# Write-back of split weight blocks to DRAM: moved to the sync queue and deferred behind later weight fetches

A Trainium2 kernel in Tile, reviewed for correctness before it was run.

## The reference

~~~python
import math
import jax, jax.numpy as jnp
from jax import lax
import numpy as np
D_MODEL = 1024
BATCH = 1
SEQ = 2048
DEPTH = 1
DEC_BATCH = 8
DEC_SEQ = 1
PAST_LEN = 16384
PAGE_SIZE = 128
D_MIX = D_MODEL
D_RET = D_MIX // 2
D_LRU = D_MIX - D_RET
N_RET_HEADS = 4
RET_HEAD_DIM = D_RET // N_RET_HEADS
N_LRU_BLOCKS = 8
LRU_BLOCK = D_LRU // N_LRU_BLOCKS
CONV_LRU = 4
CONV_FFN = 3
D_FF = ((8 * D_MODEL // 3 + 127) // 128) * 128
CHUNK = 128
ROPE_BASE = 10000.0
LRU_C = 8.0
EPS = 1e-6
N_MOD = 6
D_PROJ = 4 * D_RET + 2 * D_LRU
kernel_name = "hybrid_retention_rglru_convffn_step"
def rmsnorm(x, g):
    x32 = x.astype(jnp.float32)
    r = x32 * lax.rsqrt(jnp.mean(x32 * x32, axis=-1, keepdims=True) + EPS)
    return (r * g.astype(jnp.float32)).astype(x.dtype)
def rotary(t, pos):
    d = t.shape[-1]
    inv_freq = ROPE_BASE ** (-jnp.arange(0, d, 2, dtype=jnp.float32) / d)
    ang = pos[:, None] * inv_freq[None, :]
    cos, sin = jnp.cos(ang), jnp.sin(ang)
    t1, t2 = t[..., : d // 2], t[..., d // 2:]
    return jnp.concatenate([t1 * cos - t2 * sin, t1 * sin + t2 * cos], axis=-1)
def causal_dwconv(x, buf, w, b):
    K = w.shape[0]
    T = x.shape[1]
    xp = jnp.concatenate([buf.astype(x.dtype), x], axis=1)
    out = b + sum(xp[:, k:k + T] * w[k] for k in range(K))
    return out, xp[:, T:]
def retention(q, k, v, s0):
    B, H, T, d = q.shape
    C = math.gcd(CHUNK, T)
    n = T // C
    log_g = jnp.log(1.0 - 2.0 ** (-5.0 - jnp.arange(H, dtype=jnp.float32)))
    idx = jnp.arange(C, dtype=jnp.float32)
    diff = idx[:, None] - idx[None, :]
    dmask = jnp.where(diff[None] >= 0, jnp.exp(jnp.maximum(diff, 0.0)[None] * log_g[:, None, None]), 0.0)
    q_decay = jnp.exp((idx[None] + 1.0) * log_g[:, None])
    k_decay = jnp.exp((C - 1.0 - idx[None]) * log_g[:, None])
    chunk_decay = jnp.exp(C * log_g)
    def to_chunks(t):
        return t.reshape(B, H, n, C, d).transpose(2, 0, 1, 3, 4)
    def step(s, xs):
        qc, kc, vc = xs
        scores = jnp.einsum('bhid,bhjd->bhij', qc, kc) * dmask
        o = (jnp.einsum('bhij,bhjv->bhiv', scores, vc)
             + jnp.einsum('bhid,bhdv->bhiv', qc * q_decay[None, :, :, None], s))
        s_new = (s * chunk_decay[None, :, None, None]
                 + jnp.einsum('bhjd,bhjv->bhdv', kc * k_decay[None, :, :, None], vc))
        return s_new, o
    s_last, o = lax.scan(step, s0.astype(jnp.float32), (to_chunks(q), to_chunks(k), to_chunks(v)))
    o = o.transpose(1, 2, 0, 3, 4).reshape(B, H, T, d)
    return o, s_last
def rg_lru(x, h0, pos, w_r, b_r, w_i, b_i, lam):
    B, T, W = x.shape
    x32 = x.astype(jnp.float32)
    xb = x32.reshape(B, T, N_LRU_BLOCKS, LRU_BLOCK)
    r = jax.nn.sigmoid(jnp.einsum('btnd,nde->btne', xb, w_r.astype(jnp.float32)).reshape(B, T, W) + b_r)
    i = jax.nn.sigmoid(jnp.einsum('btnd,nde->btne', xb, w_i.astype(jnp.float32)).reshape(B, T, W) + b_i)
    log_a = -LRU_C * r * jax.nn.softplus(-lam.astype(jnp.float32))
    a = jnp.exp(log_a)
    mult = jnp.sqrt(-jnp.expm1(2.0 * log_a))
    mult = jnp.where((pos == 0)[None, :, None], 1.0, mult)
    bterm = mult * i * x32
    def combine(l, rr):
        a1, b1 = l
        a2, b2 = rr
        return a1 * a2, a2 * b1 + b2
    a_cum, b_cum = lax.associative_scan(combine, (a, bterm), axis=1)
    h = a_cum * h0.astype(jnp.float32)[:, None, :] + b_cum
    return h, h[:, -1]
def hybrid_layer(x, c, pos0, s_ret, s_h, s_conv_lru, s_conv_ffn,
                 w_ada, b_ada, g_mix, w_in, conv_lru_w, conv_lru_b, w_r, b_r, w_i, b_i, lam,
                 w_out, g_ffn, w_up_conv, w_up_gate, conv_ffn_w, conv_ffn_b, w_down):
    B, T, D = x.shape
    pos = pos0 + jnp.arange(T, dtype=jnp.float32)
    mod = (jax.nn.silu(c) @ w_ada + b_ada).reshape(B, N_MOD, D)[:, :, None, :]
    shift_m, scale_m, gate_m, shift_f, scale_f, gate_f = [mod[:, j] for j in range(N_MOD)]
    h = rmsnorm(x, g_mix) * (1.0 + scale_m) + shift_m
    proj = h @ w_in
    offs = np.cumsum([D_RET, D_RET, D_RET, D_RET, D_LRU])
    q, k, v, g_ret, x_lru, g_lru = jnp.split(proj, offs, axis=-1)
    def heads(t):
        return t.reshape(B, T, N_RET_HEADS, RET_HEAD_DIM).transpose(0, 2, 1, 3).astype(jnp.float32)
    qh = rotary(heads(q), pos)
    kh = rotary(heads(k), pos) * (RET_HEAD_DIM ** -0.5)
    vh = heads(v)
    o, s_ret_new = retention(qh, kh, vh, s_ret)
    mu = jnp.mean(o, axis=-1, keepdims=True)
    var = jnp.mean((o - mu) ** 2, axis=-1, keepdims=True)
    o = ((o - mu) * lax.rsqrt(var + EPS)).transpose(0, 2, 1, 3).reshape(B, T, D_RET)
    ret_out = (jax.nn.silu(g_ret.astype(jnp.float32)) * o).astype(x.dtype)
    xc, s_conv_lru_new = causal_dwconv(x_lru, s_conv_lru, conv_lru_w, conv_lru_b)
    hl, s_h_new = rg_lru(xc, s_h, pos, w_r, b_r, w_i, b_i, lam)
    lru_out = (hl * jax.nn.gelu(g_lru.astype(jnp.float32))).astype(x.dtype)
    mix = jnp.concatenate([ret_out, lru_out], axis=-1) @ w_out
    x = x + gate_m * mix
    h = rmsnorm(x, g_ffn) * (1.0 + scale_f) + shift_f
    u = h @ w_up_conv
    gv = h @ w_up_gate
    uc, s_conv_ffn_new = causal_dwconv(u, s_conv_ffn, conv_ffn_w, conv_ffn_b)
    f = (jax.nn.gelu(uc) * gv) @ w_down
    x = x + gate_f * f
    return x, s_ret_new, s_h_new, s_conv_lru_new, s_conv_ffn_new
def setup_inputs(seed: int = 0) -> dict:
    key = jax.random.key(seed)
    ks = jax.random.split(key, 40)
    f32 = jnp.float32
    nrm = lambda k, shape, s: jax.random.normal(k, shape, f32) * s
    L = DEPTH
    u = jax.random.uniform(ks[20], (L, D_LRU), f32, 0.9, 0.999)
    sa = u ** (1.0 / LRU_C)
    lam = jnp.log(sa) - jnp.log1p(-sa)
    return {
        "x_prompt": nrm(ks[0], (BATCH, SEQ, D_MODEL), 1.0),
        "x_sample": nrm(ks[1], (DEC_BATCH, DEC_SEQ, D_MODEL), 1.0),
        "c_prompt": nrm(ks[2], (BATCH, D_MODEL), 1.0),
        "c_sample": nrm(ks[3], (DEC_BATCH, D_MODEL), 1.0),
        "state_ret": nrm(ks[4], (L, DEC_BATCH, N_RET_HEADS, RET_HEAD_DIM, RET_HEAD_DIM), 0.5),
        "state_lru_h": nrm(ks[5], (L, DEC_BATCH, D_LRU), 0.5),
        "state_lru_conv": nrm(ks[6], (L, DEC_BATCH, CONV_LRU - 1, D_LRU), 1.0),
        "state_ffn_conv": nrm(ks[7], (L, DEC_BATCH, CONV_FFN - 1, D_FF), 1.0),
        "w_ada": nrm(ks[8], (L, D_MODEL, N_MOD * D_MODEL), 0.3 * D_MODEL ** -0.5),
        "b_ada": nrm(ks[9], (L, N_MOD * D_MODEL), 0.02),
        "g_mix": 1.0 + nrm(ks[10], (L, D_MODEL), 0.02),
        "w_in": nrm(ks[11], (L, D_MODEL, D_PROJ), D_MODEL ** -0.5),
        "conv_lru_w": nrm(ks[12], (L, CONV_LRU, D_LRU), CONV_LRU ** -0.5),
        "conv_lru_b": nrm(ks[13], (L, D_LRU), 0.02),
        "w_r": nrm(ks[14], (L, N_LRU_BLOCKS, LRU_BLOCK, LRU_BLOCK), LRU_BLOCK ** -0.5),
        "b_r": nrm(ks[15], (L, D_LRU), 0.02),
        "w_i": nrm(ks[16], (L, N_LRU_BLOCKS, LRU_BLOCK, LRU_BLOCK), LRU_BLOCK ** -0.5),
        "b_i": nrm(ks[17], (L, D_LRU), 0.02),
        "lam": lam,
        "w_out": nrm(ks[18], (L, D_MIX, D_MODEL), D_MIX ** -0.5),
        "g_ffn": 1.0 + nrm(ks[19], (L, D_MODEL), 0.02),
        "w_up_conv": nrm(ks[21], (L, D_MODEL, D_FF), D_MODEL ** -0.5),
        "w_up_gate": nrm(ks[22], (L, D_MODEL, D_FF), D_MODEL ** -0.5),
        "conv_ffn_w": nrm(ks[23], (L, CONV_FFN, D_FF), CONV_FFN ** -0.5),
        "conv_ffn_b": nrm(ks[24], (L, D_FF), 0.02),
        "w_down": nrm(ks[25], (L, D_FF, D_MODEL), D_FF ** -0.5),
        "g_final": 1.0 + nrm(ks[26], (D_MODEL,), 0.02),
    }
def reference(x_prompt, x_sample, c_prompt, c_sample, state_ret, state_lru_h, state_lru_conv,
              state_ffn_conv, w_ada, b_ada, g_mix, w_in, conv_lru_w, conv_lru_b, w_r, b_r, w_i,
              b_i, lam, w_out, g_ffn, w_up_conv, w_up_gate, conv_ffn_w, conv_ffn_b, w_down,
              g_final):
    yp, ys = x_prompt, x_sample
    ret_p, h_p, cl_p, cf_p = [], [], [], []
    ret_s, h_s, cl_s, cf_s = [], [], [], []
    for l in range(DEPTH):
        wts = (w_ada[l], b_ada[l], g_mix[l], w_in[l], conv_lru_w[l], conv_lru_b[l], w_r[l], b_r[l],
               w_i[l], b_i[l], lam[l], w_out[l], g_ffn[l], w_up_conv[l], w_up_gate[l],
               conv_ffn_w[l], conv_ffn_b[l], w_down[l])
        z_ret = jnp.zeros((BATCH, N_RET_HEADS, RET_HEAD_DIM, RET_HEAD_DIM), jnp.float32)
        z_h = jnp.zeros((BATCH, D_LRU), jnp.float32)
        z_cl = jnp.zeros((BATCH, CONV_LRU - 1, D_LRU), yp.dtype)
        z_cf = jnp.zeros((BATCH, CONV_FFN - 1, D_FF), yp.dtype)
        yp, sr, sh, scl, scf = hybrid_layer(yp, c_prompt, 0, z_ret, z_h, z_cl, z_cf, *wts)
        ret_p.append(sr); h_p.append(sh); cl_p.append(scl); cf_p.append(scf)
        ys, sr, sh, scl, scf = hybrid_layer(ys, c_sample, PAST_LEN, state_ret[l], state_lru_h[l],
                                            state_lru_conv[l], state_ffn_conv[l], *wts)
        ret_s.append(sr); h_s.append(sh); cl_s.append(scl); cf_s.append(scf)
    y_prompt = rmsnorm(yp, g_final)
    y_sample = rmsnorm(ys, g_final)
    return (y_prompt, y_sample,
            jnp.stack(ret_p), jnp.stack(h_p), jnp.stack(cl_p), jnp.stack(cf_p),
            jnp.stack(ret_s), jnp.stack(h_s), jnp.stack(cl_s), jnp.stack(cf_s))
_drawn_inputs = setup_inputs
def setup_inputs(seed=0):
    import zlib
    import numpy as np
    out = dict(_drawn_inputs(seed))
    spreads = {}
    factors = {'b_r': 8.0, 'b_i': 7.631, 'g_ffn': 2.688, 'conv_ffn_b': 8.0, 'g_final': 2.789}
    for name, (base, spread) in spreads.items():
        noise = np.random.default_rng([zlib.crc32(name.encode()), seed]).standard_normal(out[name].shape)
        drawn = base * np.exp(spread * noise) if base else spread * noise
        out[name] = __import__('jax').numpy.asarray(drawn.astype(out[name].dtype))
    for name, factor in factors.items():
        out[name] = (out[name] * factor).astype(out[name].dtype)
    return out
~~~

## The kernel before

This version passed the check below.

Parts that the change does not touch are left out, as marked.

~~~python
import math
from contextlib import ExitStack
import numpy as np
import concourse.bass as bass
import concourse.tile as tile
from concourse import mybir
from concourse._compat import with_exitstack
F32 = mybir.dt.float32
F32R = mybir.dt.float32r
BF16 = mybir.dt.bfloat16
AF = mybir.ActivationFunctionType
ALU = mybir.AluOpType
P = 128
D = 1024
KC = D // P
SEQ = 2048
NB = 8
PAST = 16384
H = 4
DFF = 2816
NFT = DFF // P
EPS = 1e-6
SCALE = P ** -0.5
LOOK, RAWS, RING = 4, 7, 8
HOW = "vmvmvmvm"
RATE = 0.25
WIDE, HASTE = 9, 200
SPLIT = (2, 5)
FIRST = 4
PM = 3
LAGB, LAG = 1, 2
GROUPS = [
# ... lines 33 to 36 left out
TMAX = max(n + s for _, n, s, _ in GROUPS)
BMAX = max(b - a for _, _, _, e in GROUPS for a, b in zip(e, e[1:]))
NCOL = SEQ + NB
LOG_G = np.log((1.0 - 2.0 ** (-5.0 - np.arange(H))).astype(np.float32)).astype(np.float64)
GAM = [float(np.exp(v)) for v in LOG_G]
PRODUCTS = {"P1": ("A11", "b11", "x", True), "P5": ("S1", "t1", "z", True), "P6": ("S2", "t2", "x", False),
            "P2": ("A12", "b21", "y", True), "P7": ("S3", "t3", "x", False), "P3": ("S4", "b22", "z", False),
            "P4": ("A22", "t4", "x", False)}
LEFT = {v[0] for v in PRODUCTS.values()}
# ... lines 46 to 49 left out
WIDTHS = sorted({w for gi in range(len(GROUPS)) for _, w in chunks_of(gi)}, reverse=True)
C_ID, C_TRI, C_MS, C_EP, C_QM, C_SP, C_KD = 0, 128, 256, 260, 264, 280, 292
NCST = C_KD + H * len(WIDTHS)
# ... lines 53 to 75 left out
def hybrid_step(ctx: ExitStack, tc: tile.TileContext, I, O):
    nc = tc.nc
    V, S, G, T = nc.vector, nc.scalar, nc.gpsimd, nc.tensor
    con = ctx.enter_context(tc.tile_pool(name="con", bufs=1))
    rp = ctx.enter_context(tc.tile_pool(name="r", bufs=3))
    wp = ctx.enter_context(tc.tile_pool(name="w", bufs=RING))
    xp = ctx.enter_context(tc.tile_pool(name="x", bufs=9))
    fp = ctx.enter_context(tc.tile_pool(name="f", bufs=12))
    tp = ctx.enter_context(tc.tile_pool(name="t", bufs=10))
    sp = ctx.enter_context(tc.tile_pool(name="s", bufs=3))
    dp = ctx.enter_context(tc.tile_pool(name="d", bufs=1, space=bass.MemoryType.DRAM))
    pm = ctx.enter_context(tc.tile_pool(name="pm", bufs=PM, space=bass.MemoryType.PSUM))
    pt = ctx.enter_context(tc.tile_pool(name="pt", bufs=8 - PM, space=bass.MemoryType.PSUM))
    def ctile(cols, name, dt=F32):
        return con.tile([P, cols], dt, tag=name, name=name)
    def ttile(name):
        return tp.tile([P, BMAX + 4], F32, tag="t", name=name)
    def psm(name):
        return pm.tile([P, 512], F32, tag="m", name=name)
    def pst(name):
        return pt.tile([P, 512], F32, tag="t", name=name)
    def slot(name, dt=F32):
        return xp.tile([P, 4, TMAX], dt, tag="x", name=name)
    def raw(name):
        return rp.tile([P, 1024], F32, tag="r", name=name)
    def rtiny(name):
        return sp.tile([P, P], F32R, tag="wide", name=name, bufs=WIDE)
    def tiny(cols, name):
        if cols == P:
            return sp.tile([P, P], F32, tag="wide", name=name, bufs=WIDE)
        return sp.tile([P, cols], F32, tag=name, name=name, bufs=1 if cols > 32 or name[:3] == "sp_" else None)
    def rows(src, pat, **kw):
        return src.rearrange(pat, **kw)
    crow = tiny(P, "c_rows")
    nc.sync.dma_start(out=crow[0:8, :], in_=rows(I["c_prompt"], "b (k c) -> (b k) c", c=P))
    nc.sync.dma_start(out=crow[8:72, :], in_=rows(I["c_sample"], "b (k c) -> (b k) c", c=P))
    cst = ctile(NCST, "cst")
    S.dma_start(out=cst, in_=I["cst"])
# ... lines 114 to 173 left out
        d_ = tiny(4, "sp_d")
        V.tensor_scalar(out=d_, in0=t_, scalar1=1.0, scalar2=None, op0=ALU.add)
        V.reciprocal(d_, d_)
        V.tensor_scalar(out=t_, in0=t_, scalar1=-1.0, scalar2=1.0, op0=ALU.mult, op1=ALU.add)
        V.tensor_tensor(out=t_, in0=t_, in1=d_, op=ALU.mult)
        for _ in range(4):
            V.tensor_tensor(out=t_, in0=t_, in1=t_, op=ALU.mult)
        V.tensor_scalar(out=d_, in0=t_, scalar1=2.0, scalar2=None, op0=ALU.add)
        V.reciprocal(d_, d_)
        V.tensor_tensor(out=t_, in0=t_, in1=d_, op=ALU.mult)
        w2_ = tiny(4, "sp_w")
        V.tensor_tensor(out=w2_, in0=t_, in1=t_, op=ALU.mult)
        V.memset(d_, 1.0 / 17.0)
        for n in (15, 13, 11, 9, 7, 5, 3, 1):
            V.tensor_tensor(out=d_, in0=d_, in1=w2_, op=ALU.mult)
            V.tensor_scalar(out=d_, in0=d_, scalar1=1.0 / n, scalar2=None, op0=ALU.add)
        V.tensor_tensor(out=d_, in0=d_, in1=t_, op=ALU.mult)
        V.tensor_scalar(out=y_, in0=lam, scalar1=-1.0, scalar2=0.0, op0=ALU.mult, op1=ALU.max)
        V.scalar_tensor_tensor(out=y_, in0=d_, scalar=2.0, in1=y_, op0=ALU.mult, op1=ALU.add)
        V.tensor_scalar(out=sp2, in0=y_, scalar1=2.0, scalar2=None, op0=ALU.mult)
    wri = ctile(8 * P, "wri")
    G.memset(wri, 0.0)
    wriv = wri.rearrange("p (g t c) -> p g t c", g=2, t=4)
    for gi, nm in enumerate(("w_r", "w_i")):
        src = I[nm][0].rearrange("(t u) d e -> u d t e", u=2)
        for u in range(2):
            nc.gpsimd.dma_start(out=wriv[64 * u:64 * u + 64, gi, :, 64 * u:64 * u + 64], in_=src[u])
    for i in range(1, len(stage)):
        if i % 2:
            two = ttile("rows")
        vrows.append(load_rows_dma(i, two[:, P * ((i - 1) % 2):P * ((i - 1) % 2) + P], nc.gpsimd))
    oc = ctile(300, "oc")
    V.memset(oc, 0.0)
    o_h = oc[:, 0:4]
    o_lc = oc[:, 4:16].rearrange("p (k t) -> p k t", t=4)
    o_hs = oc[:, 16:48].rearrange("p (b t) -> p b t", t=4)
    o_ls = oc[:, 48:80].rearrange("p (b t) -> p b t", t=4)
    o_fp = oc[:, 80:124].rearrange("p (j t) -> p j t", t=NFT)
    o_fs = oc[:, 124:300].rearrange("p (b t) -> p b t", t=NFT)
    mod = ctile(48 * 9, "mod")
    modv = mod.rearrange("p (j k b) -> p j k b", k=KC, b=9)
    units = {}
    split = {}
    once = set()
    pairs = {}
    def block():
        return wp.tile([P, 1024], F32R, tag="blk", name="wb")
    def rtile(name):
        return wp.tile([P, 512], F32, tag="raw", name=name, bufs=RAWS)
    def load_rows_of(kind, a, c):
        r_ = rtile("wr")
        nc.sync.dma_start(out=r_, in_=I[kind][0, a:a + P, c:c + 512])
        return r_
    def load_cols_of(kind, a, h):
        r_ = rtile("wr")
        nc.sync.dma_start(out=r_.rearrange("p (k c) -> p k c", c=P),
                          in_=I[kind][0, 512 * h:512 * h + 512, a:a + P].rearrange("(k p) c -> p k c", p=P))
        return r_
    def late(key):
        kind, a = key[0], key[1]
        if kind == "w_in":
            t = a // P
            return t % 4 == 3 or t >= 16 and t % 4 == 2 or t < 16 and t % 4 == 0
        return kind == "w_out" and a % 512 >= 2 * P
    def parts(key, w, src=None, lo_on=G):
        if src is None:
            nc.sync.dma_start(out=w.bitcast(F32), in_=split[key])
        else:
            S.activation(out=w[:, 0:512], in_=src, func=AF.Copy)
            lo_on.tensor_tensor(out=w[:, 512:1024], in0=src, in1=w[:, 0:512].bitcast(F32), op=ALU.subtract)
            nm = "_".join(str(v) for v in key)
            if late(key) and key not in once:
                once.add(key)
                return [w[:, 512 * i:512 * i + 512].rearrange("p (k c) -> p k c", c=P) for i in range(2)]
            split[key] = dp.tile([P, 1024], F32, tag=nm, name=nm)
            (nc.gpsimd if lo_on is G else nc.sync).dma_start(out=split[key], in_=w.bitcast(F32))
        return [w[:, 512 * i:512 * i + 512].rearrange("p (k c) -> p k c", c=P) for i in range(2)]
    def fetch(key, r_=None, lo_on=G):
        kind, a = key[0], key[1]
        if kind == "ada01":
            src = I["w_ada"][0, key[2] * P:(key[2] + 1) * P, 0:2 * D].rearrange(
                "p (j c) -> p j c", j=2)[:, :, a * 512:(a + 1) * 512]
            if isinstance(r_, tuple):
                for j in range(2):
                    nc.sync.dma_start(out=r_[j], in_=src[:, j])
            else:
                nc.sync.dma_start(out=r_.rearrange("p (j c) -> p j c", j=2), in_=src)
                r_ = (r_[:, 0:512], r_[:, 512:1024])
            units[key] = [h[:, c:c + 256] for h in r_ for c in (0, 256)]
        elif kind == "w_ada":
            r_ = [load_rows_of(kind, key[2] * P, a * D + 512 * h) for h in range(2)]
            units[key] = [r_[h][:, c:c + 256] for h in range(2) for c in (0, 256)]
        elif kind in ("w_down", "w_out"):
            units[key] = parts(key, block(), None if key in split else load_rows_of(kind, a, 512 * key[2]), lo_on)
        elif kind == "w_in":
            both = []
            for h in range(2):
                r_ = None if key + (h,) in split else load_cols_of(kind, a, h)
                both.append(parts(key + (h,), block(), r_, lo_on))
            units[key] = [(both[k // 4][0][:, k % 4, :], both[k // 4][1][:, k % 4, :]) for k in range(KC)]
        else:
            fetch_operand(key, lo_on)
    def fetch_operand(key, lo_on):
        kind, i, nm = key
        if key in split:
            units[key] = parts(key, block())
            return
        pr = pairs.setdefault((kind, i), {})
        def A(n):
            if n not in pr:
                pr[n] = load_cols_of(kind, P * (2 * i + int(n[1]) - 1), int(n[2]) - 1)
            return pr[n]
        def total(n, x, y, op):
            pr[n] = rtile("ws")
            V.tensor_tensor(out=pr[n], in0=x, in1=y, op=op)
        if nm == "S1":
            total("S1", A("A21"), A("A22"), ALU.add)
            total("S2", pr["S1"], A("A11"), ALU.subtract)
        elif nm == "S2":
            total("S4", A("A12"), pr["S2"], ALU.subtract)
        elif nm == "S3":
            total("S3", A("A11"), A("A21"), ALU.subtract)
        units[key] = parts(key, block(), A(nm) if nm[0] == "A" else pr[nm], lo_on)
        if (i == 1 or i == 2 and kind == "w_up_conv") and nm in ("A11", "A12"):
            del pr[nm]
    def mm3(out, wh, wl, xh, xl, first, last, more=False):
        T.matmul(out, wh, xh, start=first, stop=False, skip_group_check=more)
        T.matmul(out, wh, xl, start=False, stop=False, skip_group_check=more)
        T.matmul(out, wl, xh, start=False, stop=last, skip_group_check=more)
    ada_ps = {}
    def ada_mm(j, k):
        if k == 0:
            ada_ps[j] = pst("ada")
        ada_acc(ada_ps[j], units.pop(("w_ada", j, k)), k)
        if k == KC - 1:
            ada_finish([(j, 0)], ada_ps[j])
    def ada_first(u, k):
        if k == 0:
            ada_ps[u] = pst("ada")
        ada_acc(ada_ps[u], units.pop(("ada01", u, k)), k)
        if k == KC - 1:
            ada_finish([(0, 4 * u), (1, 4 * u)], ada_ps[u])
    def ada_acc(ps, quarters, k):
        for i, w in enumerate(quarters):
            T.matmul(ps[32 * i:32 * i + 32, 0:256], cT[:, 32 * k:32 * k + 32], w,
                     start=(k == 0), stop=(k == KC - 1))
    def ada_finish(parts, ps):
        sb = rp.tile([P, 256], F32, tag="junk", name="ada_sb", bufs=1)
# ... lines 322 to 338 left out
    def advance(lst):
        while lst:
            try:
                next(lst[0])
                return True
            except StopIteration:
                lst.pop(0)
        return False
    def urgent(gen, offset=HASTE):
        while True:
            with tc.high_priority(offset=offset):
                try:
                    next(gen)
# ... lines 352 to 354 left out
    def drain(*lists):
        for lst in lists:
            while advance(lst):
                pass
    Sret = [None] * H
    fs = ctile(64, "fs")
    fsv = fs.rearrange("p (k b) -> p k b", b=NB)
    def fsplit(src, n, name, home=None):
        if home is not None:
            hi, lo = home
        else:
            hi = fp.tile([P, BMAX], F32R, tag="f", name=name + "h")
            lo = fp.tile([P, BMAX], F32R, tag="f", name=name + "l")
        S.activation(out=hi[:, 0:n], in_=src, func=AF.Copy)
        G.tensor_tensor(out=lo[:, 0:n], in0=src, in1=hi[:, 0:n].bitcast(F32), op=ALU.subtract)
        return hi[:, 0:n], lo[:, 0:n]
    def onorm(o, w, on, eps):
# ... lines 372 to 381 left out
    class Group:
# ... lines 383 to 401 left out
        def xload_dma(g, i):
            c0, w = g.pieces[i]
            xt = raw("xt")
            for r, n, src in g.rows(c0, w, I["x_prompt"], I["x_sample"]):
                nc.sync.dma_start(out=xt[r:r + n, :], in_=src)
            return xt
        def xload(g):
            g.x = [slot("x") for _ in range(2)]
            for i, (c0, w) in enumerate(g.pieces):
                xt = g.xt.pop(i) if i in g.xt else g.xload_dma(i)
                if i not in g.r1:
                    g.xstat(i, w, xt)
# ... lines 414 to 428 left out
        def xstat(g, i, w, xt):
            ss = tiny(4, "ss")
            for u in range(2):
                junk = rp.tile([P, 512], BF16, tag="junk", name="junk", bufs=1)
# ... lines 433 to 437 left out
            r_ = sp.tile([P, 1], F32, tag="r1", name="r1", bufs=8)
            G.tensor_tensor(out=r_[0:w, :], in0=ss[0:w, 3:4], in1=mhalf[0:w, 0:1], op=ALU.pow)
            g.r1[i] = r_
        def rope_load(g, b):
            if g.rope is None:
                g.rope = slot("rope")[:, 0:2, :]
            nc.sync.dma_start(out=g.rope[:, :, b[0]:b[1]],
                              in_=I["rope"][:, :, g.tok0 + b[0]:g.tok0 + b[1]].rearrange("a p t -> p a t"))
        def hstart(g):
# ... lines 447 to 500 left out
        def head_item(g, p, j, b):
            n = b[1] - b[0]
            q = g.proj(units["w_in", 512 * j + P * p], b)
            if j == 0 and b == g.blocks[0]:
                drain(soon)
                g.heads[p] = slot("head")
            dst = g.heads[p][:, j, b[0]:b[1]]
            if j < 2:
                tb = ttile("rotb")
                co, si = g.rope[:, 0, b[0]:b[1]], g.rope[:, 1, b[0]:b[1]]
                V.tensor_tensor(out=dst, in0=q, in1=co, op=ALU.mult)
                V.tensor_tensor(out=tb[0:64, 0:n], in0=q[64:128], in1=si[64:128], op=ALU.mult)
                V.tensor_tensor(out=tb[64:128, 0:n], in0=q[0:64], in1=si[0:64], op=ALU.mult)
                G.tensor_tensor(out=dst, in0=dst, in1=tb[:, 0:n], op=ALU.add)
            elif j == 2:
                S.activation(out=dst, in_=q, func=AF.Copy)
            else:
                S.activation(out=dst, in_=q, func=AF.Tanh, scale=0.5)
                V.scalar_tensor_tensor(out=dst, in0=dst, scalar=1.0, in1=q, op0=ALU.add, op1=ALU.mult)
        def ret(g, p):
            hd = g.heads[p]
            Q, K_, V_, SG = (hd[:, j, :] for j in range(4))
# ... lines 523 to 537 left out
            def part_b(c0, w, o):
                s = slice(c0, c0 + w)
                kt, vt, sT = last[c0]
                first = Sret[p] is None
                T.matmul(o[0:w, 0:P], sT[0:w, 0:w], vt[0:w], start=True, stop=first)
                if not first:
                    T.matmul(o[0:w, 0:P], Q[:, s], Sret[p], start=False, stop=True)
                T.matmul(o[:, P:2 * P], kt[0:w], vt[0:w], start=True, stop=True)
                sn = con.tile([P, P], F32, tag="S", name="S", bufs=H + 1)
# ... lines 547 to 555 left out
            def part_c(c0, w, q):
                s = slice(c0, c0 + w)
                T.transpose(q[:, 0:w], last.pop(c0)[0:w, :], ident[0:w, 0:w])
                V.scalar_tensor_tensor(out=SG[:, s], in0=q[:, 0:w], scalar=0.5, in1=SG[:, s],
                                       op0=ALU.mult, op1=ALU.mult)
            nch = len(g.chunks)
            at = 0 if p < H - 1 else nch - 1
            for i in range(nch + LAG):
                if i == at and g.ns:
                    yield from g.ret_samples(p, last)
                q = o = None
# ... lines 567 to 569 left out
                if 0 <= i - LAGB < nch:
                    o = pst("o")
                    part_b(*g.chunks[i - LAGB], o)
                if i == at + LAG and g.ns:
                    q_ = pst("oT")
                    T.transpose(q_[:, 0:P], last.pop(g.ntok), ident)
                    sv = SG[:, g.ntok:g.TC].rearrange("p (h c) -> p c h", h=2)
                    V.scalar_tensor_tensor(
                        out=sv, in0=q_[:, 0:P].rearrange("p (c x) -> p c x", x=32)[:, :, 0:2],
                        scalar=0.5, in1=sv, op0=ALU.mult, op1=ALU.mult)
                if 0 <= i - LAG:
                    part_c(*g.chunks[i - LAG], pst("oT") if q is None else q[:, 384:512])
                    for b in g.blocks:
                        if sum(g.chunks[i - LAG]) == b[0] + g.npr(b):
# ... lines 584 to 586 left out
            if g.last:
                nc.sync.dma_start(out=O["ret_p"][0, 0, p], in_=Sret[p])
        def ret_samples(g, p, last):
            hd = g.heads[p]
            s = slice(g.ntok, g.TC)
            Q, K_, V_ = (hd[:, j, s] for j in range(3))
            sr = raw("sret")
            srv = sr.rearrange("p (b v) -> p b v", v=P)
            nc.sync.dma_start(out=srv, in_=I["state_ret"][0, :, p].rearrange("b k v -> k b v"))
            n3 = 3 * NB
            kv = tiny(2 * n3, "kv3")
            for i, src in enumerate((K_, V_)):
                V.tensor_copy(kv[:, i * n3:(i + 1) * n3].rearrange("p (t b) -> p t b", b=NB),
                              src.unsqueeze(1).to_broadcast([P, 3, NB]))
            q = pst("kvTs")
            T.transpose(q[0:n3, 0:P], kv[:, 0:n3], ident)
# ... lines 603 to 607 left out
            parts = []
            for i, src in enumerate((kt, vt)):
                hi, mix = rtiny("khi")[0:n3], rtiny("kmix")[0:n3]
                m1, m2 = (cst[0:n3, C_SP + 2 * i + c:C_SP + 2 * i + c + 1] for c in range(2))
                S.activation(out=hi, in_=src, func=AF.Copy)
                V.tensor_scalar(out=hi, in0=hi.bitcast(F32), scalar1=m2, scalar2=None, op0=ALU.mult)
                V.scalar_tensor_tensor(out=mix, in0=src, scalar=m1, in1=hi.bitcast(F32),
                                       op0=ALU.mult, op1=ALU.add)
                parts.append(mix)
            vm = rp.tile([P, 1024], F32R, tag="r", name="vm")
            V.tensor_tensor(out=vm[0:n3].rearrange("p (b v) -> p b v", v=P),
# ... lines 619 to 643 left out
            for u in range(2):
                z = pst("outer")
                T.matmul(z, parts[0], vm[0:n3, u * 512:(u + 1) * 512], start=True, stop=True)
                V.scalar_tensor_tensor(out=sr[:, u * 512:(u + 1) * 512], in0=sr[:, u * 512:(u + 1) * 512],
                                       scalar=GAM[p], in1=z, op0=ALU.mult, op1=ALU.add)
            nc.sync.dma_start(out=O["ret_s"][0, :, p].rearrange("b k v -> k b v"), in_=srv)
        def home(g, p, j, b):
            if p < H - 1:
                return None
            if g.mix is None:
                g.mix = slot("mix", F32R)
            return [g.mix[:, j + i, b[0]:b[1]] for i in range(2)]
        def lru_x(g, t, b):
# ... lines 657 to 666 left out
            g.lru[t, b] = None
            soon.append(g.lru_chain(t, b, xl, xc))
        def lru_g(g, t, b):
            n = b[1] - b[0]
            q = g.proj(units["w_in", 2560 + P * t], b)
            while g.lru[t, b] is None:
                advance(soon)
            hs, xc = g.lru.pop((t, b))
            S.activation(out=xc, in_=q, func=AF.Gelu_apprx_tanh)
            V.tensor_tensor(out=xc, in0=xc, in1=hs, op=ALU.mult)
            g.mixt.setdefault(4 + t, {})[b] = fsplit(xc, n, "ml")
        def lru_chain(g, t, b, xl, xc):
# ... lines 679 to 700 left out
            G.tensor_tensor(out=s_, in0=s_, in1=rec, op=ALU.mult)
            if g.gi == 0 and b[0] == 0:
                V.memset(s_[:, 0:1], 0.5)
            G.tensor_tensor(out=ti, in0=ti, in1=s_, op=ALU.mult)
# ... lines 705 to 736 left out
        def square(g, b, k, last):
# ... lines 738 to 740 left out
            sq = g.sq.setdefault(b, [])
            sq.append(t0)
            if 1 < len(sq) and not last:
                V.tensor_tensor(out=sq[0], in0=sq[0], in1=sq.pop(), op=ALU.add)
        def norm2(g, b):
            n = b[1] - b[0]
            acc, sq = g.sq.pop(b)
            bc = pst("bc2")
            z = bc[:, 512 - 16:512]
            pcs = [(i, min(i, n - P), min(P, n - i)) for i in range(0, n, P)]
            for i, (_, r0, _) in enumerate(pcs):
                for a in (acc, sq):
                    T.matmul(z[:, 2 * i:2 * i + 2], a[:, r0:r0 + P], ones[:, 0:2],
                             start=(a is acc), stop=(a is sq))
            ss = tiny(8, "ss2")
            k = len(pcs)
# ... lines 757 to 770 left out
        def scaled(g, k, c, n, bc, out):
            V.scalar_tensor_tensor(out=out[:, 0:n], in0=g.xk(k)[:, c:c + n], scalar=modv[:, 4, k, 0:1],
                                   in1=bc[:, 0:n], op0=ALU.mult, op1=ALU.mult)
        def hilo(g, nm, k, src, B=None):
            hi, lo = g.hi(nm, k), g.lo(nm, k)
            if B is None:
                S.activation(out=hi, in_=src, func=AF.Copy)
                V.tensor_tensor(out=lo, in0=src, in1=hi.bitcast(F32), op=ALU.subtract)
            else:
                S.activation(out=hi, in_=src, func=AF.Identity, bias=B)
                V.scalar_tensor_tensor(out=lo, in0=src, scalar=B, in1=hi.bitcast(F32),
                                       op0=ALU.add, op1=ALU.subtract)
        def operands1(g, b, bc):
# ... lines 784 to 792 left out
        def operands2(g, b, bc):
            n, np_ = g.n, g.npr(b)
            B = [modv[:, 3, k, 0:1] for k in range(KC)]
            tails = []
            if np_ < n:
                rb = bc[:, np_:n].unsqueeze(1).to_broadcast([P, 4, NB])
                for u in range(2):
# ... lines 800 to 805 left out
                    V.tensor_tensor(out=tv, in0=tv, in1=modv[:, 3, ks, 0:1].to_broadcast([P, 4, NB]),
                                    op=ALU.subtract)
                    tails.append(tv)
            def second(k):
                r_ = ttile("h32")[:, 0:n]
                g.scaled(k, b[0], np_, bc, r_)
                if tails:
                    V.tensor_copy(r_[:, np_:n], tails[k // 4][:, k % 4, :])
                return r_
            g.op["t1"] = slot("op", F32R)
            c12 = []
            for k in range(4):
                c12.append(second(k))
                t1 = ttile("t1")[:, 0:n]
                V.tensor_tensor(out=t1, in0=c12[k], in1=g.raw32(k), op=ALU.subtract)
# ... lines 821 to 839 left out
            for k in range(4):
                t4 = ttile("t4")[:, 0:n]
                V.scalar_tensor_tensor(out=t4, in0=g.raw32(4 + k), scalar=B[4 + k], in1=g.raw32(k),
                                       op0=ALU.add, op1=ALU.subtract)
                t4s.append(t4)
            yield
            g.op["t4"] = slot("op", F32R)
# ... lines 847 to 849 left out
        def product(g, st, key, nm, bank, start, tile):
            wh, wl = units.pop(key)
            if start:
                st[bank] = tile("q" + bank)
            q = st[bank][:, 0:g.n]
            for k in range(4):
                mm3(q, wh[:, k, :], wl[:, k, :], g.hi(nm, k), g.lo(nm, k), start and k == 0, k == 3, not start)
            return q
        def keep(g, q, name, more=None, pool=None):
            t = ttile(name) if pool is None else pool.tile([P, BMAX], F32, tag="f", name=name)
            with tc.high_priority(offset=2 * HASTE):
                if more is None:
                    S.activation(out=t[:, 0:g.n], in_=q, func=AF.Copy)
                else:
                    V.tensor_tensor(out=t[:, 0:g.n], in0=q, in1=more[:, 0:g.n], op=ALU.add)
            return t
        def quad_item(g, st, kind, i, what, out, apart):
# ... lines 867 to 870 left out
            q = g.product(st, (kind, i, left), right, bank, start,
                          psm if bank == "y" and i < 3 else pst)
            p1 = st.get("p1")
            if what == "P1":
# ... lines 875 to 879 left out
            elif what == "P2":
                out(2 * i, 0, q, None if apart else st.pop("p1"))
            elif what == "P7":
                out(2 * i + 1, 1, q, st.pop("p5"))
            elif what == "P3":
                out(2 * i, 1, q, st.pop("u2"))
            else:
                out(2 * i + 1, 0, q, st.pop("p1") if apart else None)
        def up_out(g, ft, l, q, more):
            n = g.n
            st = g.up.setdefault(ft, {})
            u, cv = ttile("u"), ttile("cv")
            st[l] = u
            with tc.high_priority(offset=2 * HASTE):
                if more is None:
                    S.activation(out=u[:, 2:2 + n], in_=q, func=AF.Copy)
                else:
# ... lines 897 to 900 left out
            if l == 0:
                S.activation(out=u[:, 0:2], in_=o_fp[:, :, ft], func=AF.Copy)
                st["c"] = sp.tile([P, 2], F32, tag="uc", name="uc", bufs=8)
# ... lines 904 to 926 left out
        def fhome(g, ft, b):
            if ft < NFT - 2:
                return None
            if g.flast is None:
                g.flast = slot("flast", F32R)
            return [g.flast[:, 2 * (ft % 2) + i, b[0]:b[1]] for i in range(2)]
        def gate_out(g, ft, l, q, more):
            n = g.n
            cv = g.cv.pop((ft, l))[:, 0:n]
            if more is not None:
                t = more[:, 0:n]
                with tc.high_priority(offset=2 * HASTE):
                    V.tensor_tensor(out=t, in0=q, in1=more[:, 0:n], op=ALU.add)
                q = t
            V.tensor_tensor(out=cv, in0=cv, in1=q, op=ALU.mult)
            g.fft.setdefault(ft, {})[g.blocks[l]] = fsplit(cv, n, "ff", g.fhome(ft, g.blocks[l]))
        def final(g, b):
            if b[1] == g.TC and g.ns:
                for u in range(2):
                    g.gate_samples(5, u, 4)
            for c0 in range(b[0], b[1], P):
# ... lines 948 to 950 left out
                for u in range(2):
# ... lines 952 to 954 left out
                    junk = rp.tile([P, 512], BF16, tag="junk", name="junk", bufs=1)
                    S.activation(out=junk[0:w, :], in_=q[0:w, :], func=AF.Square,
                                 accum_out=ss[0:w, u:u + 1])
                    qs.append(q)
                V.tensor_tensor(out=ss[0:w, 2:3], in0=ss[0:w, 0:1], in1=ss[0:w, 1:2], op=ALU.add)
                V.tensor_scalar(out=ss[0:w, 3:4], in0=ss[0:w, 2:3], scalar1=1.0 / D, scalar2=EPS,
# ... lines 961 to 963 left out
                for u in range(2):
                    yu, gu = y[0:w, u * 512:(u + 1) * 512], g.gfin[0:w, u * 512:(u + 1) * 512]
                    V.scalar_tensor_tensor(out=yu, in0=qs[u][0:w, :], scalar=ss[0:w, 4:5], in1=gu,
                                           op0=ALU.mult, op1=ALU.mult)
                for r, n, dst in g.rows(c0, w, O["y_prompt"], O["y_sample"]):
                    nc.sync.dma_start(out=dst, in_=y[r:r + n, :])
                yield
        def final_end(g, b):
# ... lines 972 to 974 left out
            for u in (1, 0):
                for i, (_, r0, _) in enumerate(pcs):
                    q = (psm if u == 0 and i else pst)("yT")
                    for k in range(4):
                        T.transpose(q[:, k * P:(k + 1) * P], g.x[u][:, k, b[0] + r0:b[0] + r0 + P], ident)
                    qs[i, u] = q
            acc, sq = g.sq.pop(b)
            z = pst("fz")
            for i, (_, r0, _) in enumerate(pcs):
                for a in (acc, sq):
                    T.matmul(z[:, 2 * i:2 * i + 2], a[:, r0:r0 + P], ones[:, 0:2], start=(a is acc), stop=(a is sq))
            ss, k = tiny(8, "ss2"), len(pcs)
            V.tensor_scalar(out=ss[:, 0:k], in0=z[:, 0:2 * k].rearrange("p (i t) -> p i t", t=2)[:, :, 0],
                            scalar1=1.0 / D, scalar2=EPS, op0=ALU.mult, op1=ALU.add)
            G.tensor_tensor(out=ss[:, 4:4 + k], in0=ss[:, 0:k], in1=mhalf[:, 0:k], op=ALU.pow)
            for i, (c, r0, w) in enumerate(pcs):
                y = slot("y").rearrange("p a t -> p (a t)")
                for u in (1, 0):
                    yu, gu, r_ = y[:, u * 512:(u + 1) * 512], g.gfin[:, u * 512:(u + 1) * 512], ss[:, 4 + i:5 + i]
                    if i == 1:
                        S.activation(out=yu, in_=qs[i, u], func=AF.Identity, scale=r_)
                        G.tensor_tensor(out=yu, in0=yu, in1=gu, op=ALU.mult)
                    else:
                        V.scalar_tensor_tensor(out=yu, in0=qs[i, u], scalar=r_, in1=gu, op0=ALU.mult, op1=ALU.mult)
                    for r, m, dst in g.rows(b[0] + c, w, O["y_prompt"], O["y_sample"]):
                        (nc.sync if u else S).dma_start(out=dst[:, u * 512:(u + 1) * 512],
                                                        in_=yu[c - r0 + r:c - r0 + r + m, :])
            yield
    def put(c0, n, dsts):
# ... lines 1004 to 1008 left out
        for ap, m in dsts:
            nc.sync.dma_start(out=ap, in_=sb[r:r + m, :])
            r += m
    def small_outputs():
# ... lines 1013 to 1018 left out
        put(212, 88, [(O["ffn_conv_s"][0, 4:8, 1, :].rearrange("b (t c) -> b t c", c=P), 88)])
        nc.sync.dma_start(out=O["lru_conv_s"][0, :, 0:2, :], in_=I["state_lru_conv"][0, :, 1:3, :])
        nc.sync.dma_start(out=O["ffn_conv_s"][0, :, 0, :], in_=I["state_ffn_conv"][0, :, 1, :])
    gs = [Group(i) for i in range(len(GROUPS))]
    def group_items(g, nxt):
        out = []
        def add(keys, rate, fn, *a):
            out.append((keys, rate, fn, a))
        def head(p, by_block=False):
            jb = [(j, b) for j in range(4) for b in g.blocks]
# ... lines 1029 to 1031 left out
            for n, (j, b) in enumerate(jb):
                if n == 4 and early:
                    add([], 0, lambda: (drain(bg), bg.append(g.ret(p))))
                add([("w_in", 512 * j + P * p)] if b == g.blocks[0] else [], 1,
                    g.head_item, p, j, b)
            if not early:
                add([], 0, lambda: bg.append(g.ret(p)))
        def lru(t):
            for c, fn in ((2048, g.lru_x), (2560, g.lru_g)):
                for b in g.blocks:
                    add([("w_in", c + P * t)] if b == g.blocks[0] else [], 1, fn, t, b)
        def out_(ps, order, rate):
            rows_, its, had = [512 * i + P * p for p in ps for i in range(2)], [], None
            def item(b, m, ks, norm):
                while any(b not in g.mixt.get(q, {}) for p in ps for q in (p, 4 + p)):
                    advance(bg)
                g.down_item(ks, [g.mixt[q] for p in ps for q in (p, 4 + p)], 2, b, m)
# ... lines 1049 to 1052 left out
                past = g.past.setdefault(b, [])
                past.append(m)
                if len(past) > 1:
                    g.square(b, past[-2], False)
                if len(past) == KC:
                    g.square(b, m, True)
                    soon.append(urgent(g.norm2(b)))
            for b, m in order:
                ks = [("w_out", a, m // 4) for a in rows_]
                its.append(([] if had == m // 4 else ks, rate, item, (b, m, ks, H - 1 in ps)))
                had = m // 4
            return its
# ... lines 1065 to 1069 left out
        def dn(ii, order, rate=1):
            fts, its, had = [2 * i + j for i in ii for j in range(2)], [], None
            def item(ks, b, m):
                g.down_item(ks, [g.fft[ft] for ft in fts], 5, b, m)
                if g.last and NFT - 1 in fts and b == g.blocks[-1]:
                    g.gate_samples(5, m, 1)
                    g.square(b, m, (b, m) == order[-1])
            for b, m in order:
                ks = [("w_down", P * ft, m // 4) for ft in fts]
                its.append(([] if had == m // 4 else ks, rate, item, (ks, b, m)))
                had = m // 4
            return its
        both = [(b, m) for h in range(2) for b in g.blocks for m in range(4 * h, 4 * h + 4)]
        apart = ([(g.blocks[0], m) for m in range(KC)] + [(g.blocks[1], m) for m in (4, 5, 6, 7, 0, 1, 2, 3)])
        UP, GATE = "w_up_conv", "w_up_gate"
# ... lines 1085 to 1103 left out
        for it in its:
            out.append(it)
            due += 0.45 * min(it[1], 1)
            if ahead and due >= 1:
                due -= 1
                key = ahead.pop(0)
                add([key], 0, units.pop, key)
        for kind in (UP, GATE):
            for what in ("P1", "P2"):
# ... lines 1113 to 1122 left out
        for i in range(1, np_):
            if nxt is not None and i == 4:
                add([], 0, lambda: bg.append(nxt.xstats()))
            d = dn((i - 1,), both) if i < np_ - 1 else []
            some = [(kind, what) for kind in (UP, GATE) for what in seq
                    if (kind, i) not in early or what not in ("P1", "P2")]
            for n, (kind, what) in enumerate(some):
                quad(kind, i, what)
                take = 0 if n < 1 else 1 if n < 2 and i > 1 else 2
                out.extend(d[:take])
                d = d[take:]
            out.extend(d)
        if nxt is not None:
            def start():
                drain(bg)
                soon.append(nxt.xload())
                soon.append(nxt.hstart())
                soon.extend(nxt.norm1(b, HOW) for b in nxt.blocks)
# ... lines 1141 to 1224 left out
_INS = ["x_prompt", "x_sample", "c_prompt", "c_sample", "state_ret", "state_lru_h", "state_lru_conv",
# ... lines 1226 to 1228 left out
_OUTS = [("y_prompt", (1, SEQ, D)), ("y_sample", (NB, 1, D)), ("ret_p", (1, 1, H, P, P)),
# ... lines 1230 to 1232 left out
_TC = {"schedule_with_timeline_sim": True}
def kernel(**inputs):
# ... lines 1235 to 1239 left out
    for name, a in [(n, inputs[n]) for n in _INS] + [("cst", cst), ("rope", rope)]:
        a = np.ascontiguousarray(a)
        arrays["in_" + name] = a
        ins[name] = nc.dram_tensor("in_" + name, a.shape, mybir.dt.from_np(a.dtype), kind="ExternalInput").ap()
    for name, shape in _OUTS:
        outs[name] = nc.dram_tensor("out_" + name, shape, F32, kind="ExternalOutput").ap()
# ... lines 1246 to 1250 left out
~~~

## The change

The first time a weight block is split into its high and low parts (the second time, if its key is late), the kernel keeps the split in a DRAM tile so that later token groups can reload it without repeating the work. The write-back was issued at once, mostly from the GpSimd queue. It is now put on a list and issued from the sync queue two fetches later, ordered behind the most recent weight load. This frees GpSimd from descriptor work and keeps a write that still waits for its low part from standing in front of the next loads.

~~~diff
--- before.py
+++ after.py
@@ -215,20 +215,27 @@
     units = {}
     split = {}
     once = set()
     pairs = {}
+    writes, last_load, fetched = [], [None], [0]
+    def write_out(n):
+        fetched[0] += 1
+        while writes and writes[0][0] <= fetched[0] - n:
+            _, dst, src = writes.pop(0)
+            with tc.issue_after(last_load[0].ins):
+                nc.sync.dma_start(out=dst, in_=src)
     def block():
         return wp.tile([P, 1024], F32R, tag="blk", name="wb")
     def rtile(name):
         return wp.tile([P, 512], F32, tag="raw", name=name, bufs=RAWS)
     def load_rows_of(kind, a, c):
         r_ = rtile("wr")
-        nc.sync.dma_start(out=r_, in_=I[kind][0, a:a + P, c:c + 512])
+        last_load[0] = nc.sync.dma_start(out=r_, in_=I[kind][0, a:a + P, c:c + 512])
         return r_
     def load_cols_of(kind, a, h):
         r_ = rtile("wr")
-        nc.sync.dma_start(out=r_.rearrange("p (k c) -> p k c", c=P),
-                          in_=I[kind][0, 512 * h:512 * h + 512, a:a + P].rearrange("(k p) c -> p k c", p=P))
+        last_load[0] = nc.sync.dma_start(
+            out=r_.rearrange("p (k c) -> p k c", c=P), in_=I[kind][0, 512 * h:512 * h + 512, a:a + P].rearrange("(k p) c -> p k c", p=P))
         return r_
     def late(key):
         kind, a = key[0], key[1]
         if kind == "w_in":
@@ -236,18 +243,18 @@
             return t % 4 == 3 or t >= 16 and t % 4 == 2 or t < 16 and t % 4 == 0
         return kind == "w_out" and a % 512 >= 2 * P
     def parts(key, w, src=None, lo_on=G):
         if src is None:
-            nc.sync.dma_start(out=w.bitcast(F32), in_=split[key])
+            last_load[0] = nc.sync.dma_start(out=w.bitcast(F32), in_=split[key])
         else:
             S.activation(out=w[:, 0:512], in_=src, func=AF.Copy)
             lo_on.tensor_tensor(out=w[:, 512:1024], in0=src, in1=w[:, 0:512].bitcast(F32), op=ALU.subtract)
             nm = "_".join(str(v) for v in key)
             if late(key) and key not in once:
                 once.add(key)
                 return [w[:, 512 * i:512 * i + 512].rearrange("p (k c) -> p k c", c=P) for i in range(2)]
             split[key] = dp.tile([P, 1024], F32, tag=nm, name=nm)
-            (nc.gpsimd if lo_on is G else nc.sync).dma_start(out=split[key], in_=w.bitcast(F32))
+            writes.append((fetched[0], split[key], w.bitcast(F32)))
         return [w[:, 512 * i:512 * i + 512].rearrange("p (k c) -> p k c", c=P) for i in range(2)]
     def fetch(key, r_=None, lo_on=G):
         kind, a = key[0], key[1]
         if kind == "ada01":
@@ -272,8 +279,9 @@
                 both.append(parts(key + (h,), block(), r_, lo_on))
             units[key] = [(both[k // 4][0][:, k % 4, :], both[k // 4][1][:, k % 4, :]) for k in range(KC)]
         else:
             fetch_operand(key, lo_on)
+        write_out(3)
     def fetch_operand(key, lo_on):
         kind, i, nm = key
         if key in split:
             units[key] = parts(key, block())
~~~

## The check

The check is the build for the chip, then a run in the instruction-level simulator with its race detector on. The run must end, and the outputs must be finite and agree with the reference within bounds. The ways it can end:

A. it passes
B. a data race: two accesses to the same memory (SBUF, PSUM or DRAM) that nothing orders, a PSUM bank conflict among them
C. a semaphore race: a wait that different increments can meet, or an increment or clear that is not ordered with a wait and can change what the wait sees
D. deadlock or hang: instructions wait on each other for ever, whether the build finds the cycle, the simulator stops, or the run times out
E. NaN or inf turns up in an output or on the way
F. wrong values: finite, but they differ from the reference by more than the check allows
G. a read of memory that was never written or still holds another tile's data, or an access out of bounds
H. the build refuses the kernel: no space, an operand or instruction that the hardware rules do not allow, or a check of the builder such as low-precision accumulation
I. the chip stops the program with an error

## The review, before the run

**Delay, counted.** `parts` records `fetched[0]` before `write_out(3)` increments it, so fetch f records f. The write is released when `f <= fetched[0] - 3`, which is the end of fetch f+2. Both halves of a `w_in` key carry the same f, and the list drains in FIFO order. The write is therefore in program order before any fetch numbered f+3 or later.

**Read of `split[key]` before its write.** This is the main risk. `split[key]` is set at once, so a second fetch of the key at f+1 or f+2 would trace a read of an unwritten DRAM tile.
- `w_in` and up/gate keys, apart from the `ahead` keys, occur once per group, so their next use is many fetches away.
- `w_down` and `w_out` in the `apart` order go half 0, half 1, half 0. With two rows per item that is k0a, k0b, k1a, k1b, k0a, so the distance is 4. The write of k0a is traced after k1a, one fetch before the re-read is traced. With four rows the distance is 8.
- Late keys write only on their second fetch, and the next use after that is in a later group.
- The `ahead` keys are fetched and popped, then fetched again. Their list is not shown. In-order use of several keys keeps the distance at or above 3. This is the least visible place.

**Lifetime of `w` in the ring of 8.** A fetch takes at most two `blk` tiles. Fetches f to f+2 allocate at most six blocks before the write of f is traced, so the ring cannot need that slot back first. Tile counts the deferred DMA as an accessor, so the slot is not released until the DMA has read it. With the lookahead of `LOOK` = 4, the pending blocks should still be unconsumed and already counted as live.

**Cycle through `issue_after`.** The write of f must follow the last load recorded by the end of fetch f+2.
- If that load goes into a block, its index is at most five past the first block of f. It therefore needs slots only from blocks older than f.
- Those older blocks' writes are tied to loads traced earlier still.
- If it goes into a raw tile, the raw slots are freed by the split, sum or ada matmul operations. None of these reads the DRAM copy.
- The `activation` that frees a raw tile needs a block slot, and again the release of the blocks at least eight back is enough to give one.

Every new edge points backward in trace order, so no cycle appears. The sync queue order comes out of the scheduler as a valid order of these edges.

**Ordering of data.** The DMA reads `w` after the ScalarE copy and the subtract on `lo_on`. It writes a `dp` tile with its own tag, and the reload reads that same tile. All three are tile accesses, so the semaphores are generated. Moving from GpSimd to sync does not weaken this, because queue order is not what protects the reload. The Trainium skill's DMA page says that a dependent DMA must wait on the completion semaphore, and the tracked dependency supplies that wait.

**`last_load[0]` being None.** A write is listed only after a source tile was loaded. Those loads go through `load_rows_of` or `load_cols_of`, which set it. The `ada01` path does not set it, but it creates no write either. Every recorded load is on `nc.sync`, the same engine as the write, so the edge applies.

**Unflushed tail.** Writes from the last two fetches would never be issued. By the final group every reused key should already be in `split`, so nothing should be pending. An unread copy would not affect an output in any case.

**Dtypes and descriptors.** Source and destination are both F32 views of [128, 1024], so there is no cast, and HWDGE accepts a plain copy. Each row is one contiguous run, far below the descriptor limit.

**Numerics.** The stored bytes are the same as before. PSUM use and matmul order in the source are untouched.

**Least trust:** the re-fetch distance for the unseen `ahead` list, then slot pressure while that list is interleaved with `w_out` items.

Chances: A 74%, B 3%, C 1%, D 9%, E 2%, F 2%, G 5%, H 3%, I 1%.

Forecast: A

## The result

The version passed the check. It also gave the right result on a Trainium2 chip.

## An earlier try

An earlier version of this change produced NaN or inf:

~~~text
NonfiniteError: w_out_384_1_12812 has 131072 nan elements, 100%
~~~

From that version to this one:

~~~diff
--- before.py
+++ after.py
@@ -210,22 +210,23 @@
     o_ls = oc[:, 48:80].rearrange("p (b t) -> p b t", t=4)
     o_fp = oc[:, 80:124].rearrange("p (j t) -> p j t", t=NFT)
     o_fs = oc[:, 124:300].rearrange("p (b t) -> p b t", t=NFT)
     mod = ctile(48 * 9, "mod")
     modv = mod.rearrange("p (j k b) -> p j k b", k=KC, b=9)
     units = {}
     split = {}
     once = set()
     pairs = {}
-    writes, last_load = [], [None]
+    writes, last_load, fetched = [], [None], [0]
     def write_out(n):
-        while len(writes) > n:
-            dst, src = writes.pop(0)
+        fetched[0] += 1
+        while writes and writes[0][0] <= fetched[0] - n:
+            _, dst, src = writes.pop(0)
             with tc.issue_after(last_load[0].ins):
                 nc.sync.dma_start(out=dst, in_=src)
     def block():
         return wp.tile([P, 1024], F32R, tag="blk", name="wb")
     def rtile(name):
         return wp.tile([P, 512], F32, tag="raw", name=name, bufs=RAWS)
     def load_rows_of(kind, a, c):
         r_ = rtile("wr")
         last_load[0] = nc.sync.dma_start(out=r_, in_=I[kind][0, a:a + P, c:c + 512])
@@ -246,19 +247,19 @@
             last_load[0] = nc.sync.dma_start(out=w.bitcast(F32), in_=split[key])
         else:
             S.activation(out=w[:, 0:512], in_=src, func=AF.Copy)
             lo_on.tensor_tensor(out=w[:, 512:1024], in0=src, in1=w[:, 0:512].bitcast(F32), op=ALU.subtract)
             nm = "_".join(str(v) for v in key)
             if late(key) and key not in once:
                 once.add(key)
                 return [w[:, 512 * i:512 * i + 512].rearrange("p (k c) -> p k c", c=P) for i in range(2)]
             split[key] = dp.tile([P, 1024], F32, tag=nm, name=nm)
-            writes.append((split[key], w.bitcast(F32)))
+            writes.append((fetched[0], split[key], w.bitcast(F32)))
         return [w[:, 512 * i:512 * i + 512].rearrange("p (k c) -> p k c", c=P) for i in range(2)]
     def fetch(key, r_=None, lo_on=G):
         kind, a = key[0], key[1]
         if kind == "ada01":
             src = I["w_ada"][0, key[2] * P:(key[2] + 1) * P, 0:2 * D].rearrange(
                 "p (j c) -> p j c", j=2)[:, :, a * 512:(a + 1) * 512]
             if isinstance(r_, tuple):
                 for j in range(2):
                     nc.sync.dma_start(out=r_[j], in_=src[:, j])
@@ -273,19 +274,19 @@
             units[key] = parts(key, block(), None if key in split else load_rows_of(kind, a, 512 * key[2]), lo_on)
         elif kind == "w_in":
             both = []
             for h in range(2):
                 r_ = None if key + (h,) in split else load_cols_of(kind, a, h)
                 both.append(parts(key + (h,), block(), r_, lo_on))
             units[key] = [(both[k // 4][0][:, k % 4, :], both[k // 4][1][:, k % 4, :]) for k in range(KC)]
         else:
             fetch_operand(key, lo_on)
-        write_out(2)
+        write_out(3)
     def fetch_operand(key, lo_on):
         kind, i, nm = key
         if key in split:
             units[key] = parts(key, block())
             return
         pr = pairs.setdefault((kind, i), {})
         def A(n):
             if n not in pr:
                 pr[n] = load_cols_of(kind, P * (2 * i + int(n[1]) - 1), int(n[2]) - 1)
~~~

## Which parts matter

Each of these was run through the same check:

- the change without its part at lines 225 to 225 (from `nc.sync.dma_start(out=r_, in_=I[kind][0, a:a + P, c:c + 512])`) of the kernel before: passed the check
- the change without its part at lines 229 to 230 (from `nc.sync.dma_start(out=r_.rearrange("p (k c) -> p k c", c=P),`) of the kernel before: passed the check
- the change without its part at lines 240 to 240 (from `nc.sync.dma_start(out=w.bitcast(F32), in_=split[key])`) of the kernel before: passed the check

## Why

**The earlier try decides the main point.** It stopped with `w_out_384_1_12812 has 131072 nan elements, 100%`. That is 128 × 1024 elements, the whole DRAM copy for key `("w_out", 384, 1)`, so nothing had been written when it was read.

That version released writes with `while len(writes) > n:` and `n` = 2. Only a fetch that appended a new write could push an old one out. Reloads and `w_ada` fetches append nothing, so up to two writes stayed on the list for as long as no further block was split for saving.

The key fits. 384 % 512 = 384 is at least 256, so `late` is true and its copy is saved only on its second fetch. In the half orders shown, half 1 is fetched once per pass over the weights, so that second fetch falls in a later group, after the first group has saved most other copies. `rows_` ends with 384 and 896 when `ps` ends in 3. The last two half-1 writes would then be exactly the two left waiting. Some calls are left out above, so this placement is an inference. The message alone shows that the copy was unwritten.

**Why the present rule holds.** `writes.append((fetched[0], split[key], w.bitcast(F32)))` stamps the write with the fetch number f. `write_out(3)` runs at the end of every `fetch`, whichever branch it took. The early `return` in `fetch_operand` leaves only that helper. `fetched[0] += 1` therefore advances on reloads too. After fetch f+2 the counter is f+3, and `writes[0][0] <= fetched[0] - n` is true. No write waits longer than that if two more fetches follow.

**Re-read distance.** With half order 0, 1, 0 and two rows, the fetches are k0a, k0b, k1a, k1b, k0a. The write of k0a is traced at the end of the third and the reload belongs to the fifth. Once the write precedes the reload in the traced code, the tile dependency makes the reload wait for it. A re-fetch at f+1 or f+2 would read an unwritten tile, since `split[key]` is set at once. Part of the fetch order is left out; the pass closes it for this program.

**Ring of eight blocks.** A `w_in` fetch takes two blocks. Taking f's first block as number 0, fetches f to f+2 use at most numbers 0 to 5. Block 8, the first that must wait for a slot of blocks 0 to 7 to come back, comes after the deferred read of block 0 is traced. With `write_out(5)` and five `w_in` fetches in a row the write would come after blocks 8 and 9, while slot 0 waits for that write. If the load named in `issue_after` needed that slot, directly or through others, the two would wait on each other (not run).

**The anchor load.** Three runs each left out one of the changed load statements, and with it one assignment to `last_load[0]`. All passed. No single one of these anchors is needed for the right values, and in each run some load had been recorded by the first release. Recording none would leave `last_load[0]` as None and fail at `.ins` while building (not run).

**What is not settled.** The try and the final version differ in both the rule and the number, so the smallest safe number is not shown. Nor is any gain in speed. Writes stamped in the last two fetches are never issued; this is harmless only because no later fetch reads them.

## On a chip

The version also gave the right result on a Trainium2 chip, so a wrong value there is not left open for this run. The Trainium skill's page "DMA: Bandwidth & Descriptors" says that DMAs sharing a queue are not ordered on their data, so the reload rests on the tracked wait and not on both transfers now being on `nc.sync`. Nothing shown measures whether the change is faster.

## The review in hindsight

The forecast was right. The deciding step was the count in "Delay, counted": a write stamped f is released at "the end of fetch f+2". The review then compared that with a re-fetch in half order 0, 1, 0 with two rows, "so the distance is 4". The ring count, "at most six blocks" against eight slots, answered part of the deadlock side in the same way.

It also named the right danger: `split[key]` is set at once, so a reload can be traced before the write. The earlier try failed through that same kind of read.

One point is thin. The review does not say that the counter also advances on fetches that add no write. That is the difference in rule between this version and the try that produced NaN; the number differs too. "Unflushed tail" considers writes left at the end of the program, but not why writes cannot be stranded in the middle. The fact follows from `write_out(3)` standing at the end of `fetch`, outside every branch.

Its section on `last_load[0]` is not contradicted by the three left-out runs, which show that no one of the assignments is needed to pass the check.

## What to carry to other kernels

When a write is moved onto a list to be issued later, check what advances the list. A rule based on the list's length strands the last entries once nothing new is appended, and a later reload then reads memory that was never written, as the earlier try did. Tie the release to an event that keeps happening, such as every fetch, and compare its delay with the shortest distance to a re-read and with the number of buffers in the ring. For the data itself, rely on a wait for the first DMA's completion, because the Trainium skill's DMA page says that sharing a queue does not order it.
